# A change to a kernel

A Trainium2 kernel in Tile. Each change is traced through the code before it is run; then its result is given, and at the end why.

## The inputs

From the reference program:

~~~python
D_MODEL = 1024
BATCH = 1
SEQ = 2048
DEPTH = 2
DEC_BATCH = 1
DEC_SEQ = 512
PAST_LEN = 128
HEAD_DIM = 64
N_HEADS = D_MODEL // HEAD_DIM
N_KV_HEADS = N_HEADS // 4
GROUP = N_HEADS // N_KV_HEADS
ATTN_WIDTH = N_HEADS * HEAD_DIM
KV_WIDTH = N_KV_HEADS * HEAD_DIM
ATTN_IN_WIDTH = 2 * ATTN_WIDTH + 2 * KV_WIDTH
WINDOW = 128
BLOCK = 128
NUM_BUCKETS = 32
MAX_DISTANCE = 128
N_FGROUPS = 4
FGROUP_CH = D_MODEL // N_FGROUPS
FOURIER_WIDTH = D_MODEL
RMS_EPS = 1e-6
N_MIXERS = 2
N_ATTN_LAYERS = (DEPTH + 1) // 2
N_FOURIER_LAYERS = DEPTH // 2
kernel_name = "hybrid_window_gqa_fnet_encoder"
_drawn_inputs = setup_inputs
def setup_inputs(seed: int = 0) -> dict:
    key = jax.random.key(seed)
    ks = jax.random.split(key, 12)
    f32 = jnp.float32
    return {
        "x_prompt": jax.random.normal(ks[0], (BATCH, SEQ, D_MODEL), f32),
        "x_sample": jax.random.normal(ks[1], (DEC_BATCH, DEC_SEQ, D_MODEL), f32),
        "rel_bias": 0.5 * jax.random.normal(ks[2], (NUM_BUCKETS, N_HEADS), f32),
        "attn_norm": 1.0 + 0.02 * jax.random.normal(ks[3], (N_ATTN_LAYERS, D_MODEL), f32),
        "attn_w_in": jax.random.normal(ks[4], (N_ATTN_LAYERS, D_MODEL, ATTN_IN_WIDTH), f32) * D_MODEL ** -0.5,
        "attn_w_out": jax.random.normal(ks[5], (N_ATTN_LAYERS, ATTN_WIDTH, D_MODEL), f32) * ATTN_WIDTH ** -0.5,
        "attn_sink": 0.5 * jax.random.normal(ks[6], (N_ATTN_LAYERS, N_HEADS), f32),
        "fourier_norm": 1.0 + 0.02 * jax.random.normal(ks[7], (N_FOURIER_LAYERS, D_MODEL), f32),
        "fourier_w_gate": jax.random.normal(ks[8], (N_FOURIER_LAYERS, D_MODEL, FOURIER_WIDTH), f32) * D_MODEL ** -0.5,
        "fourier_w_out": jax.random.normal(ks[9], (N_FOURIER_LAYERS, FOURIER_WIDTH, D_MODEL), f32) * FOURIER_WIDTH ** -0.5,
        "final_norm": 1.0 + 0.02 * jax.random.normal(ks[10], (D_MODEL,), f32),
    }
def setup_inputs(seed=0):
    import zlib
    import numpy as np
    out = dict(_drawn_inputs(seed))
    spreads = {}
    factors = {'attn_norm': 8.0, 'attn_sink': 8.0, 'fourier_norm': 36.032, 'final_norm': 8.532}
    for name, (base, spread) in spreads.items():
        noise = np.random.default_rng([zlib.crc32(name.encode()), seed]).standard_normal(out[name].shape)
        drawn = base * np.exp(spread * noise) if base else spread * noise
        out[name] = __import__('jax').numpy.asarray(drawn.astype(out[name].dtype))
    for name, factor in factors.items():
        out[name] = (out[name] * factor).astype(out[name].dtype)
    return out
~~~

## The kernel

This version passes the check below. Parts that the changes do not touch are left out, as marked.

~~~python
import math
from collections import namedtuple
from contextlib import ExitStack
import concourse.bass as bass
from concourse import mybir
from concourse.masks import make_identity
from concourse._compat import with_exitstack
F32 = mybir.dt.float32
F32R = mybir.dt.float32r
BF16 = mybir.dt.bfloat16
I32 = mybir.dt.int32
AF = mybir.ActivationFunctionType
ALU = mybir.AluOpType
PSUM = bass.MemoryType.PSUM
ISSUE = mybir.DependencyInfo(mybir.DependencyClass.NoSync, mybir.DependencyReason.DATA)
DRAM = bass.MemoryType.DRAM
P = 128
D = 1024
SEQ = 2048
DEC = 512
T = SEQ + DEC
KD = D // P
# ... lines 23 to 27 left out
LINE = 512
LATE = (8, 9)
AGAIN = (0, 10, 11, 12)
CH = 512
CHUNKS = [(2048, SEQ, T), (0, 0, SEQ), (512, 0, SEQ), (1024, 0, SEQ), (1536, 0, SEQ)]
def f32(ap):
    return ap.bitcast(F32)
# ... lines 35 to 37 left out
):
    nc = tc.nc
    PE, ACT, DVE, POOL, SP = nc.tensor, nc.scalar, nc.vector, nc.gpsimd, nc.sync
    cpool = ctx.enter_context(tc.tile_pool(name="cpool", bufs=1))
    main = ctx.enter_context(tc.tile_pool(name="main", bufs=1))
    xp = ctx.enter_context(tc.tile_pool(name="xp", bufs=1))
    wstack = ctx.enter_context(ExitStack())
    wp = wstack.enter_context(tc.tile_pool(name="wp", bufs=1, side="right"))
    dram = ctx.enter_context(tc.tile_pool(name="dram", bufs=1, space=DRAM))
    pstack = ctx.enter_context(ExitStack())
    banks = [pstack.enter_context(tc.tile_pool(name="psum", bufs=4, space=PSUM))]
    ident = cpool.tile([P, P], F32, name="ident")
    make_identity(nc, ident)
    mhalf = cpool.tile([P, 8], F32, name="mhalf")
    POOL.memset(mhalf, -0.5)
    g0s = cpool.tile([P, KD], F32, name="g0s")
    x1d = dram.tile([T, D], F32, name="x1d")
    s2d = [dram.tile([n, D], F32, name=f"s2d{i}") for i, n in enumerate((SEQ, DEC))]
    odd = dram.tile([3, 2, P, D], F32, name="odd")
    gsd = dram.tile([4, P, D], F32, name="gsd")
    wsd = [dram.tile([P, 2, D], F32R, name=f"wsd{i}") for i in range(28)]
    evd = dram.tile([3, 2, P, D], F32, name="evd")
    sumd = [[dram.tile([P, 2, 512], F32, name=f"sumd{r}_{k}") for k in range(4)] for r in range(2)]
    b21d = [dram.tile([P, 2, 512], F32R, name=f"b21d{k}") for k in range(4)]
    fbd = [dram.tile([P, 2, 512], F32R, name=f"fbd{k}") for k in range(KD)]
# ... lines 63 to 69 stand in the diff
        return main.tile(shape, dtype, align_bytes=LINE, tag="hT", bufs=8, name=name)
    def inv_rms(ss, n, name, place=lambda ins: None):
        inv = main.tile([P, 8], F32, tag="inv", bufs=2, name=name)
# ... lines 73 to 81 stand in the diff
        if late:
            after(load, late)
        last_fetch[0] = load
        return w32
    def load_w(c, n, name, lo_engine=None, late=None, w32=None):
        w = wp.tile([P, 2, D], F32R, align_bytes=LINE, tag="w", bufs=4, name=f"w{name}")
        if c == 1 and n in AGAIN:
            w32 = xtile([P, D], F32, f"w32{name}")
            SP.dma_start(w32, w_in[n])
            ACT.copy(w[:, 0], w32)
            DVE.tensor_tensor(w[:, 1], w32, f32(w[:, 0]), ALU.subtract)
# ... lines 93 to 97 left out
        if w32 is None:
            w32 = fetch_w(n, name, late)
        ACT.copy(w[:, 0], w32)
        if lo_engine is None:
            for i in range(4):
                cs = slice(i * 256, i * 256 + 256)
                POOL.tensor_tensor(w[:, 1, cs], w32[:, cs], f32(w[:, 0, cs]), ALU.subtract)
        else:
            last_low[0] = lo_engine.tensor_tensor(w[:, 1], w32, f32(w[:, 0]), ALU.subtract)
# ... lines 107 to 109 left out
    stage, res_tile, ready, chain, last_fetch, last_low = [], [], {}, {}, [None], [None]
    def after(ins, anchor):
        if anchor is not None:
            tc.add_manual_dep(ins.ins, anchor.ins.name, ISSUE, reason="issue order")
    def seq(engine, ins):
        after(ins, chain.get(engine))
        chain[engine] = ins
        return ins
    def pe(ins):
        return seq(PE, ins) if PE in chain else ins
    def attention_phase():
        with ExitStack() as es:
            ap = es.enter_context(tc.tile_pool(name="attn", bufs=1))
            spsum = es.enter_context(tc.tile_pool(name="spsum", bufs=1, space=PSUM))
            stage.append(lambda name: wp.tile([P, D], F32, align_bytes=LINE, tag="uT", bufs=8, name=name))
            stage.append(lambda name: xtile([P, D], F32, name))
            def stats(c):
                tok, lo_t, hi_t = CHUNKS[c]
                nt = min(640, hi_t - tok) // P
                ss = main.tile([P, 8], F32, tag="ss", bufs=2, name=f"ss{c}")
                xs = []
                def one(i):
                    if i:
                        sq = ACT.activation(xs[i - 1], xs[i - 1], AF.Square, accum_out=ss[:, i - 1 : i])
                        if c > 1:
                            seq(ACT, sq)
                        else:
                            after(sq, last_exp[0])
# ... lines 138 to 159 left out
            def make_h(c, invb, between={}):
# ... lines 161 to 163 left out
                for k in range(KD):
                    if invb is None:
                        if k % 2 == 0:
                            xk2 = wp.tile([P, 2, CH], F32, align_bytes=LINE, tag="uT", bufs=8, name=f"xk{c}_{k}")
# ... lines 168 to 174 left out
                    h = main.tile([P, 2, CH], F32R, align_bytes=LINE, tag="hT", bufs=8, name=f"h{c}_{k}")
                    gk = g0s[:, k : k + 1]
                    hi = ACT.activation(h[:, 0, :], xk[:, :CH], AF.Copy, scale=gk)
                    lo = DVE.scalar_tensor_tensor(h[:, 1, :], xk[:, :CH], gk, f32(h[:, 0, :]), ALU.mult, ALU.subtract)
# ... lines 179 to 198 left out
            for i in range(WARM):
                warm = PE.matmul(ps, idle[:, :P], idle, start=True, stop=True)
                if i == WARM // 2:
                    turned = PE.transpose(gp, g0r, ident[:KD, :KD])
# ... lines 203 to 211 left out
            parts = [(0, 0, 256), (0, 256, 512), (0, 512, 1024), (1, 0, 512), (1, 512, 1024)]
            def piece(i):
                t, c0, c1 = parts[i]
# ... lines 215 to 224 left out
                hi = ACT.copy(w[:, 0, cs], w32[:, cs])
                lo = DVE.tensor_tensor(w[:, 1, cs], w32[:, cs], f32(w[:, 0, cs]), ALU.subtract)
# ... lines 227 to 267 left out
            def kv_proj(c, hs, halo, norms=None, early=None):
                tok, lo_t, hi_t = CHUNKS[c]
                first = tok == lo_t
# ... lines 271 to 286 left out
                def wslice(w, k, c0, n):
                    hi, lo = w[k // 4]
# ... lines 289 to 349 left out
            def qg_proj(c, p, hs, res, invb=None):
# ... lines 351 to 364 left out
                def evac_q():
# ... lines 366 to 368 left out
                    lo = DVE.scalar_tensor_tensor(qab[:, 1], ps, -0.125, f32(qab[:, 0]), ALU.mult, ALU.subtract)
# ... lines 370 to 388 left out
            def attention(c, p, res, uTs):
# ... lines 390 to 392 left out
                def start(behind=None):
# ... lines 394 to 400 left out
                    uT = wp.tile([P, 2, CH], F32R, align_bytes=LINE, tag="uT", bufs=8, name=f"uT{c}_{p}")
# ... lines 402 to 474 left out
                def parts(b):
                    gb, k0, k1 = span(b)
                    for h, ps in enumerate(st.pop(("pt", b))):
                        hi, lo = (st["pts"][:, i, b % 2, k0:k1, :, 64 * h : 64 * h + 64] for i in range(2))
                        seq(ACT, ACT.copy(hi, ps[:, k0:k1]))
                        seq(DVE, DVE.tensor_tensor(lo, ps[:, k0:k1], f32(hi), ALU.subtract))
                def av(b):
# ... lines 482 to 490 left out
                    for n, (kb, at, to) in enumerate(todo):
                        v = vblk[kb][:, g].rearrange("p a d -> p (a d)")
                        for part in range(2):
                            pt = pts[:, part].rearrange("p b k h q -> p (b k) (h q)")[:, at]
                            pe(PE.matmul(
                                to, v, pt, start=n == part == 0, stop=part == 1 and n in (1, len(todo) - 1),
                                skip_group_check=n > 1,
                            ))
                def out_evac(b):
# ... lines 500 to 503 left out
                    uT = st["uT"]
# ... lines 505 to 510 left out
                    s, hi, lo = (t.rearrange("p (b q) -> p b q", b=2) for t in (res["s"][:, cs], uT[:, 0, cs], uT[:, 1, cs]))
# ... lines 512 to 524 left out
            def out_proj(c, uTs):
# ... lines 526 to 528 left out
                def mm(half, k, tiles):
# ... lines 530 to 534 left out
                    hi, lo = st["w", k // 2]
# ... lines 536 to 563 left out
                        DVE.tensor_tensor(xt, xt, st["ps"][i], ALU.add)
# ... lines 565 to 579 left out
            def gate_sums(k):
                rows = []
                def load():
                    for r in (2 * k, 2 * k + 1):
                        t = xtile([P, 2, 512], F32, f"w32g{r}")
                        src = w_gate[:, r // 2, :, (r % 2) * 512 : (r % 2) * 512 + 512]
# ... lines 586 to 597 left out
                def more():
# ... lines 599 to 603 left out
            def out_sums(k):
                rows = []
                def load():
                    for r in (k, k + 4):
                        t = xtile([P, 2, 512], F32, f"w32e{r}")
                        src = w_fout[:, r // 2, :, (r % 2) * 512 : (r % 2) * 512 + 512]
# ... lines 610 to 619 left out
                def split(dst, row, half):
                    src = rows[row][:, half]
# ... lines 622 to 638 left out
            def quarters(place, k):
                t = ready["B", k] = place([P, 2, 512], F32, f"w32B_{k}")
                for half, r in enumerate((2 * k, 2 * k + 1)):
                    after(SP.dma_start(t[:, half], w_gate[half, r // 2, :, (r % 2) * 512 : (r % 2) * 512 + 512]), last_exp[0])
            def ahead():
# ... lines 644 to 646 left out
                def even_odd():
                    t = ready["chan"] = xtile([P, 2, 2, 256], F32R, "chan_sb")
                    src = ready["table"].rearrange("p (a n o) -> p o a n", a=2, o=2)
# ... lines 650 to 677 left out
            for c in range(len(CHUNKS)):
# ... lines 679 to 729 left out
                for n in range(17):
                    new = (at[n // 2], 2 * (n % 2)) if n < 16 else None
# ... lines 732 to 737 left out
                    behind = None
                    if c == 0 and n in (8, 10):
                        fetches[n // 2 + 2]()
                        behind = last_fetch[0]
# ... lines 742 to 746 left out
                    if new:
                        one, two = order
# ... lines 749 to 764 left out
                    if new:
                        for j in range(2):
                            new[0].exps(one, j)
# ... lines 768 to 770 left out
                    if new:
                        if n < 15:
                            for j in range(2):
                                new[0].biased(two, j)
                        while late:
                            late.pop()()
                        new[0].divide(one, 0, False)
                        for j in range(2):
                            new[0].exps(two, j)
                        new[0].divide(one, 1, on_act == one)
                        for j in range(2):
                            new[0].divide(two, j, j and on_act == two)
                    for i in range(quota[2 * n] if n < 15 else 18 - n):
                        (work or op).pop(0)()
# ... lines 785 to 797 left out
                    for i in range(half):
                        (work or op).pop(0)()
                chain.pop(PE)
# ... lines 801 to 806 left out
    def fourier_phase(tail):
        with ExitStack() as es:
            fp = es.enter_context(tc.tile_pool(name="four", bufs=1, reuse_waits="tile"))
            psum2 = es.enter_context(tc.tile_pool(name="psum2", bufs=3, space=PSUM, side="right", reuse_waits="tile"))
            gb = fp.tile([P, D], F32, tag="gb", bufs=1, name="g1b")
            mir = fp.tile([P, 8], I32, name="mir")
            def left(shape, dtype, name):
                return fp.tile(shape, dtype, align_bytes=LINE, tag="L", bufs=20, name=name)
            def right(shape, dtype, name):
                return zp.tile(shape, dtype, align_bytes=LINE, tag="R", bufs=16, name=name)
            ch = ready["chan"]
            def zt(name):
                return right([P, D], F32, name)
            def split(t, src, lo_engine=DVE):
                ACT.copy(t[:, 0], src)
                for cs in (slice(0, 256), slice(256, 512)) if lo_engine is POOL else (slice(0, 512),):
                    lo_engine.tensor_tensor(t[:, 1, cs], src[:, cs], f32(t[:, 0, cs]), ALU.subtract)
                return t[:, 0], t[:, 1]
            def split_T(src, name, flip=False):
                out = []
                for hf in range(2):
                    ps = bank(f"tr{name}_{hf}")
                    for k in range(4):
                        c0 = (hf * 4 + k) * P
                        PE.transpose(ps[:, k * P : (k + 1) * P], src[:, c0 : c0 + P], ident)
                    t = main.tile([P, 2, 512], F32R, align_bytes=LINE, tag="hT", bufs=8, name=f"tT{name}_{hf}")
                    src4 = ps.rearrange("p (k q) -> p k q", k=4)
                    if flip:
                        src4 = src4[:, :, ::-1]
                    hi, lo = (t[:, i].rearrange("p (k q) -> p k q", k=4) for i in range(2))
                    ACT.copy(hi, src4)
                    DVE.tensor_tensor(lo, src4, f32(hi), ALU.subtract)
# ... lines 839 to 844 stand in the diff
                ACT.activation(junk, src, AF.Square, accum_out=ss[:, 0:1])
                return inv_rms(ss, 1, f"inv{name}", place)
            class Pair:
                def __init__(self, n, ts):
                    self.n, self.ts, self.x, self.ps, self.A, self.F, self.S = n, ts, [None, None], {}, {}, {}, {}
# ... lines 850 to 854 left out
                def norms(self, i):
                    xt = self.x[i]
                    inv = sumsq(xt, f"b{self.ts[i]}")
                    after(DVE.scalar_tensor_tensor(xt, xt, inv[:, 0:1], gb, ALU.mult, ALU.mult), last_z[0])
                def turn(self, i, hf):
                    name = f"b{self.ts[i]}_{hf}"
                    ps = bank(f"tr{name}")
                    for k in range(4):
                        c0 = (k * 2 + hf) * P
                        PE.transpose(ps[:, k * P : (k + 1) * P], self.x[i][:, c0 : c0 + P], ident)
                    self.ps[i, hf] = ps
                    if (i, hf) != (1, 0):
                        self.A[i, hf] = self.own(ps, name)
                def own(self, src, name):
                    t = htile([P, 2, 512], F32R, f"tT{name}")
                    ACT.copy(t[:, 0], src)
                    DVE.tensor_tensor(t[:, 1], src, f32(t[:, 0]), ALU.subtract)
                    return t[:, 0], t[:, 1]
                def odd(self):
                    ps = self.ps[1, 1]
                    DVE.scalar_tensor_tensor(ps, ps, -2.0, self.F[1], ALU.mult, ALU.add)
                    self.diff = self.own(ps, f"d{self.n}")
                def sums(self, i):
                    ps, F = self.ps, self.F
                    if i in (1, 4):
                        self.pair = xtile([P, 2, 512], F32, f"s{i}_{self.n}")
                    out = F[i] = self.pair[:, i in (2, 3)]
                    if i % 2:
                        ACT.copy(out, ps[1, 0])
                    a, b, op = {
                        1: lambda: (out, ps[1, 1], ALU.add),
                        2: lambda: (F[1], ps[0, 0], ALU.subtract),
                        3: lambda: (ps[0, 0], out, ALU.subtract),
                        4: lambda: (ps[0, 1], F[2], ALU.subtract),
                    }[i]()
                    DVE.tensor_tensor(out, a, b, op)
                def parts(self, i):
                    self.S[i] = split(left([P, 2, 512], F32R, f"S{i}_{self.n}"), self.F[i])
                def z(self, hf):
                    t = self.ts[0]
                    if hf == 0:
                        self.zs[0] = zt(f"z{t}")
                    ps = bank(f"z{t}_{hf}")
                    for gg in range(2):
                        gs = slice((hf * 2 + gg) * P, (hf * 2 + gg + 1) * P)
# ... lines 900 to 932 left out
            def more():
# ... lines 934 to 938 left out
            def gates(pr, hooks):
# ... lines 940 to 956 left out
                four = range(4)
# ... lines 958 to 979 left out
                prod(W, S[3], wg["T3"], four, False)
# ... lines 981 to 986 left out
                if pr is not pairs[-1]:
                    hook(5)
                prod(W, A[1, 1], wg["N4"], (0, 1), False)
                if pr is pairs[-1]:
# ... lines 991 to 995 left out
            def take(w32, k, place, *names):
                for w, half in sorted(zip(names, range(2))):
# ... lines 998 to 1005 left out
            def radix4(z, name):
                e = zt(f"e{name}")
                tt(e, z[0], z[2], ALU.add)
                tt(z[0], z[0], z[2], ALU.subtract)
                tt(z[2], z[1], z[3], ALU.add)
                tt(z[1], z[1], z[3], ALU.subtract)
                tt(z[3], e, z[2], ALU.subtract)
# ... lines 1013 to 1017 left out
            pairs = [Pair(2 * gi + i // 2, tiles[i : i + 2]) for gi, tiles in enumerate(order) for i in (0, 2)]
# ... lines 1019 to 1024 left out
            for i, s in enumerate(tail):
# ... lines 1026 to 1029 left out
                    second((4, 5).index(i) ^ 1)
                if i in (8, 10):
                    pairs[1].norms((8, 10).index(i) ^ 1)
                if 1 <= i < 9:
                    w, k = split_steps[i - 1]
# ... lines 1035 to 1041 stand in the diff
                pr.turn(1, 1)
                pr.sums(1)
                pr.odd()
            def turns2(pr):
                pr.turn(0, 0)
                pr.sums(2)
                pr.parts(1)
                pr.turn(0, 1)
                pr.sums(4)
                pr.parts(2)
            def turns3(pr):
                pr.parts(4)
            def turns4(pr):
                pr.sums(3)
                pr.parts(3)
# ... lines 1057 to 1068 left out
            for hf in range(2):
                pr.turn(0, hf)
            for hf in range(2):
                pr.z(hf)
# ... lines 1073 to 1075 left out
            pr.parts(1)
            pr.parts(2)
            turns3(pr)
            turns4(pr)
            more()
            more()
# ... lines 1082 to 1084 left out
            for n, pr in enumerate(pairs[:-1]):
# ... lines 1086 to 1103 left out
            def gated(name, r, place):
                s2 = place([P, D], F32, f"s2{name}_{r[0]}")
                src, off = (s2d[0], 0) if r[0] < SEQ else (s2d[1], SEQ)
# ... lines 1107 to 1114 left out
            def halves_of(name, gr, gs, hf):
                out = []
                for i, g in enumerate((gr, gs)):
                    if g is not None:
                        t = main.tile([P, 2, 512], F32R, align_bytes=LINE, tag="hT", bufs=8, name=f"g{name}_{hf}_{i}")
                        gv = g[:, hf * 512 : hf * 512 + 512]
                        ACT.copy(t[:, 0], gv)
                        DVE.tensor_tensor(t[:, 1], gv, f32(t[:, 0]), ALU.subtract)
# ... lines 1123 to 1125 left out
            def position(name, tab, gr, gs, tiles, loads=None, parts=None, between=None, later=None):
                s2s, tb = loads or position_loads(name, tab, tiles)
                cs, sn, ns = [(tb[:, 2 * i], tb[:, 2 * i + 1]) for i in range(3)]
                bp = bank(f"B{name}")
                us = [zt(f"u{name}_{i}") for i in range(len(tiles))]
                for hf in range(2):
                    if hf and between:
                        between()
                    ts = parts[hf] if parts and parts[hf] else halves_of(name, gr, gs, hf)
                    def acc(out, tabs, c0, n):
                        for i, (w, t) in enumerate(zip(tabs, ts)):
                            v = [
                                t[:, part].rearrange("p (g c) -> p g c", g=2)[:, :, c0 : c0 + n]
# ... lines 1139 to 1141 left out
                    a = bank(f"A{name}_{hf}")[:, :260].rearrange("p (g c) -> p g c", g=2)
                    acc(a, (cs, ns), 0, 130)
                    b = bp[:, hf * 256 : hf * 256 + 256].rearrange("p (g c) -> p g c", g=2)
                    acc(b, (sn, cs), P, P)
                    uv = [u.rearrange("p (g c) -> p g c", g=4)[:, 2 * hf : 2 * hf + 2] for u in us]
                    ACT.copy(uv[0][:, :, 0 : P + 1], a[:, :, 0 : P + 1])
                    re, im = uv[0][:, :, 1:P], b[:, :, 1:P]
                    for v in uv[1:]:
                        ACT.copy(v[:, :, 0 : P + 1 : P], a[:, :, 0 : P + 1 : P])
                        DVE.tensor_tensor(v[:, :, 1:P], re, im, ALU.add)
                        DVE.tensor_tensor(v[:, :, P + 1 : 256], re, im, ALU.subtract)
                    DVE.tensor_tensor(uv[0][:, :, P + 1 : 256], re, im, ALU.add)
                    last_b[0] = DVE.tensor_tensor(re, re, im, ALU.subtract)
                for u, s2 in zip(us, s2s):
                    if later is None:
                        DVE.tensor_tensor(u, u, s2, ALU.mult)
                    else:
                        later.append(lambda u=u, s2=s2: after(DVE.tensor_tensor(u, u, s2, ALU.mult), last_c[0]))
                return list(zip(us, tiles))
# ... lines 1161 to 1163 left out
            def normed(x2, r):
                inv = sumsq(x2, f"f{r[0]}")
                after(DVE.scalar_tensor_tensor(x2, x2, inv[:, 0:1], gfb, ALU.mult, ALU.mult), last_b[0])
# ... lines 1167 to 1170 left out
                return x2
            def finish(uT, r):
                r0 = r[0]
                x2 = residual(r)
# ... lines 1175 to 1200 stand in the diff
                def sums(self, i):
# ... lines 1202 to 1208 stand in the diff
                        1: lambda: (out, ps[1, 1], ALU.add),
                        2: lambda: (F[1], ps[0, 0], ALU.subtract),
                        3: lambda: (ps[0, 0], out, ALU.subtract),
                        4: lambda: (ps[0, 1], F[2], ALU.subtract),
                    }[i]()
                    DVE.tensor_tensor(out, a, b, op)
# ... lines 1215 to 1227 stand in the diff
                    self.own(1, 1)
                def products(self, hooks, last=False):
                    A, S, four = self.A, self.S, range(4)
                    (xa, xb), q = self.x2, (slice(0, 512), slice(512, 1024))
# ... lines 1232 to 1235 left out
                    prod(W, A[0, 0], wo[0:4], four, True)
                    add(xa, 0, W)
                    hooks[0]()
                    prod(Z, S[1], ft["T1"], four, True)
                    add(xb, 1, Z)
                    def third():
                        prod(W, S[2], ft["T2"], four, False)
                        add(xa, 1, W)
                    hooks[1](third)
                    prod(Z, S[4], wo[12:16], four, False)
                    add(xa, 1, Z)
                    X = psum2.tile([P, 512], F32, tag="acc", name=f"Xo{self.n}")
                    prod(X, A[0, 1], wo[4:8], four, True)
                    add(xa, 0, X)
                    hooks[2]()
                    if not last:
                        normed(xa, self.us[0][1])
                    else:
                        ya, yb = zt("ya"), zt("yb")
                        turned = DVE.tensor_tensor(ya, xa, gfb, ALU.mult)
                        inv = sumsq(xa, "fa", lambda ins: after(ins, turned))
                        scaled = ACT.activation(ya, ya, AF.Copy, scale=inv[:, 0:1])
                        SP.dma_start(out_rows(self.us[0][1]), ya)
                    prod(W, S[3], ft["T3"], four, False)
                    add(xb, 1, W)
                    if not last:
                        prod(W, A[1, 1], ft["N4"], four, False)
                        add(xb, 0, W)
                        normed(xb, self.us[1][1])
                        return
                    ss = main.tile([P, 8], F32, tag="ss", bufs=2, name="ssl")
# ... lines 1267 to 1269 left out
                    def weigh(cs, prev):
                        ins = DVE.tensor_tensor(yb[:, cs], xb[:, cs], gfb[:, cs], ALU.mult)
                        after(ins, prev)
                        return ins
                    after(square(q[1], 0), scaled)
                    add(xb, 0, W)
                    prev = None
                    for half in range(2):
                        cs = slice(half * 256, half * 256 + 256)
                        V = bank(f"Vo{half}")[:, :256]
                        prod(V, A[1, 1], [(w[0][:, cs], w[1][:, cs]) for w in ft["N4"]], four, True)
                        prev = DVE.tensor_tensor(xb[:, cs], xb[:, cs], V, ALU.add)
                        square(cs, 1 + half)
                        if not half:
                            prev = weigh(q[1], prev)
                            sums = DVE.tensor_scalar(ss[:, 0:1], ss[:, 0:1], 1.0 / D, EPS, ALU.mult, ALU.add)
                            after(sums, prev)
                        else:
                            after(prev, sums)
                    mean = DVE.scalar_tensor_tensor(ss[:, 1:2], ss[:, 1:2], 1.0 / D, ss[:, 0:1], ALU.mult, ALU.add)
                    after(mean, prev)
                    weigh(slice(0, 256), mean)
                    inv = main.tile([P, 8], F32, tag="inv", bufs=2, name="invl")
                    DVE.scalar_tensor_tensor(inv[:, 0:1], ss[:, 2:3], 1.0 / D, ss[:, 1:2], ALU.mult, ALU.add)
                    POOL.tensor_tensor(inv[:, 0:1], inv[:, 0:1], mhalf[:, 0:1], ALU.pow)
                    out = out_rows(self.us[1][1])
                    for i, on_act in ((0, False), (3, True), (2, False), (1, False)):
                        cs = slice(i * 256, i * 256 + 256)
# ... lines 1298 to 1310 left out
            def pair(k1, R, base):
                if k1 == 0 or 2 * k1 == R:
                    return [(base + k1, R, None)]
                return [(base + k1, R, None), (base + R - k1, R, k1 if R == 16 else 0)]
            pend = []
# ... lines 1316 to 1323 stand in the diff
            def sample(k1, ids, g_place, s2_places, tb_place):
                name, tiles = f"s{k1}", pair(k1, 4, SEQ)
                gl = []
                for i, place in zip(ids, g_place):
                    g = place([P, D], F32, f"gl{i}")
# ... lines 1329 to 1331 left out
                s2s = [gated(name, r, place) for r, place in zip(tiles, s2_places)]
                return name, 4 * k1, gl[0], gl[1] if len(gl) > 1 else None, tiles, (s2s, tb)
            POOL.dma_start(mir, mirror)
            first, early, wo, w32f, products = [], [], [], [], []
            def f_load(k):
                if k < 4:
                    w32f.append(None)
                    for kk in range(2):
                        t = left([P, 2, 512], F32R, f"wo{2 * k + kk}")
                        SP.dma_start(f32(t), f32(fbd[2 * k + kk]))
                        wo.append((t[:, 0], t[:, 1]))
# ... lines 1343 to 1345 left out
            def f_split(k):
                for kk in range(2):
                    t = left([P, 2, 512], F32R, f"wo{2 * k + kk}")
                    src = w32f[k][:, kk]
                    tc.keep_in_program_order(ACT.copy(t[:, 0], src))
                    DVE.tensor_tensor(t[:, 1], src, f32(t[:, 0]), ALU.subtract)
                    wo.append((t[:, 0], t[:, 1]))
            def turn_first(i):
                u, r = first[i]
                pend.append((split_T(u, f"u{r[0]}", r[2] is not None), r))
            one = sample(1, (2, 3), (xtile, xtile), (xtile, left), htile)
            gates(pairs[-1], {
                0: [lambda: f_load(0)],
                1: [lambda: f_load(1), lambda: early.append(sample(0, (0,), (left,), (xtile,), left))],
                2: [lambda: f_load(2), lambda: early.append(sample(2, (1,), (left,), (xtile,), left))],
                3: [lambda: first.extend(position(*one, later=products)), lambda: f_load(3)],
                4: [lambda: [f() for f in products], lambda: f_load(4)],
                5: [lambda: turn_first(0), lambda: f_load(5)],
                6: [lambda: turn_first(1)],
            })
            new = position(*early[0])
            f_split(4)
            new += position(*early[1])
            f_split(5)
            for k in (6, 7):
                f_load(k)
            for k in (6, 7):
                f_split(k)
            finish(*pend.pop(0))
            new = [(split_T(u, f"u{r[0]}", r[2] is not None), r) for u, r in new]
            finish(*pend.pop(0))
            pend += new
            G = {}
            w0, w2 = [], []
            for i, l in enumerate((w0, w2)):
                for a in range(3):
                    t = zt(f"ev{a}_{i}")
                    SP.dma_start(t, evd[a, i])
                    l.append(t)
                l.append(kept[i])
            A, S = ALU.add, ALU.subtract
# ... lines 1387 to 1389 left out
                tt(a, a, b, S)
                return n, a
            def emit(*ks):
                step(*((f"p{k1}", k1, *G[k1], pair(k1, 16, 0)) for k1 in ks))
            e, g4r = pm(w0[0], w0[2], "e0")
# ... lines 1395 to 1400 stand in the diff
            g2r = zt("g2r")
            DVE.scalar_tensor_tensor(g2r, df, c2, w2[0], ALU.mult, A)
            DVE.scalar_tensor_tensor(w2[0], df, -c2, w2[0], ALU.mult, A)
            g2s = zt("g2s")
# ... lines 1405 to 1409 left out
            for a in range(4):
                for i, l in enumerate((pc, qs)):
# ... lines 1412 to 1437 left out
            g5s, g3s = pm(o1c, e1s, "g5s")
            G[1], G[7], G[3], G[5] = (g1r, g1s), (g7r, g7s), (g3r, g3s), (g5r, g5s)
            for k1 in (7, 3, 5):
                for t, g in zip(god[k1], G[k1]):
                    ACT.dma_start(t, g)
# ... lines 1443 to 1449 stand in the diff
            def reads(k1):
                gl = [zt(f"go{k1}_{i}") for i in range(2)]
                for hf in range(2):
                    cs = slice(hf * 512, hf * 512 + 512)
                    for g, src in zip(gl, god[k1]):
                        SP.dma_start(g[:, cs], src[:, cs])
                return gl, table(f"p{k1}", k1, left)
            nxt = {"r": (G[1], table("p1", 1, left))}
            for k1, k2 in ((1, 7), (7, 3), (3, 5), (5, None)):
                name, tiles = f"p{k1}", pair(k1, 16, 0)
                gl, tb = nxt["r"]
                def split_g():
                    nxt["s"] = [gated(name, r, place) for r, place in zip(tiles, (xtile, left))]
# ... lines 1463 to 1465 left out
                def transform(third):
                    if not ft["N4"]:
                        f_sums("N4", left)
                    nxt["o"] = Outs(k1, position(name, k1, *gl, tiles, (nxt["s"], tb), nxt["p"], third))
                def turns():
                    nxt["o"].operands()
                    nxt["o"].load()
                    if k2:
                        nxt["r"] = reads(k2)
                o.products((split_g, transform, turns))
# ... lines 1476 to 1480 left out
    half, exact = 16, 8
# ... lines 1482 to 1484 left out
def constants():
# ... lines 1486 to 1491 left out
    def parts(a):
        m, e = np.frexp(a)
        hi = np.ldexp(np.round(m * 4096.0) / 4096.0, e)
        return hi.astype(np.float32), (a - hi).astype(np.float32)
# ... lines 1496 to 1498 left out
    chan = np.stack([h.reshape(2, P, 256) for h in parts(f)])
# ... lines 1500 to 1509 left out
def layout(x_prompt, x_sample, rel_bias, attn_norm, attn_w_in, attn_w_out, attn_sink,
# ... lines 1511 to 1520 left out
    def halves(a):
# ... lines 1522 to 1551 left out
~~~

## The check

Each version is built for the chip and then run in the instruction-level simulator with its race detector on. The run must end, and the outputs must be finite and agree with the reference within bounds. A version can fail by a data race, a semaphore race, a deadlock, NaN or inf, wrong values, a read of memory that it has not written, or a refusal by the build. The simulator fills memory that was never written with NaN and refuses most reads of bytes that still belong to an earlier tile. Tile gives a tile its slot at its first write; tiles of one tag take their slots in the order in which the code first writes them, while other ready work may be reordered; a deadlock over slots is found when the kernel is built.

## Change 1, to the kernel above

~~~diff
--- before.py
+++ after.py
@@ -63,7 +63,28 @@
     ftd = {w: [dram.tile([P, 2, 512], F32R, name=f"f{w}d{k}") for k in range(4)] for w in ("T1", "T2", "T3", "N4")}
     god = {k1: [dram.tile([P, D], F32, name=f"god{k1}_{i}") for i in range(2)] for k1 in (7, 3, 5)}
     def bank(name):
+        if ring:
+            return ring[0][:, slot()]
         return banks[-1].tile([P, 512], F32, tag="bank", name=name)
+    ring, used = [], [0]
+    def slot():
+        used[0] += 1
+        return (used[0] - 1) % 5
+    def half_turns(tiles):
+        views = []
+        for src in tiles:
+            a, b = sorted((slot(), slot()))
+            two = ring[0][:, a : b + 1 : b - a]
+            views.append(two.rearrange("p h (k q) -> p k h q", k=KD))
+            for k in range(KD):
+                for h in range(2):
+                    hp = slice(64 * h, 64 * h + 64)
+                    seq("turns", PE.transpose(
+                        two[:, h, 64 * k : 64 * k + 64], src[hp, k * P : (k + 1) * P], ident[hp, hp]
+                    ))
+        return views
+    def quarters(t):
+        return t.rearrange("p (k h q) -> p k h q", k=4, h=2)
     def xtile(shape, dtype, name):
         return xp.tile(shape, dtype, align_bytes=LINE, tag="x", bufs=4, name=name)
     def htile(shape, dtype, name):
@@ -73,9 +94,11 @@
         place(DVE.tensor_scalar(inv[:, :n], ss[:, :n], 1.0 / D, EPS, ALU.mult, ALU.add))
         POOL.tensor_tensor(inv[:, :n], inv[:, :n], mhalf[:, :n], ALU.pow)
         return inv
-    def matmul3(out, a, b, start, stop, more=False):
+    def matmul3(out, a, b, start, stop, more=False, behind=None):
         for i, j in ((0, 0), (0, 1), (1, 0)):
-            pe(PE.matmul(out, a[i], b[j], start=start and i + j == 0, stop=stop and i == 1, skip_group_check=more))
+            ins = pe(PE.matmul(out, a[i], b[j], start=start and i + j == 0, stop=stop and i == 1, skip_group_check=more))
+            after(ins, behind)
+        return ins
     def fetch_w(n, name, late=None):
         w32 = stage[late is not None or n > 19 or n in (6, 7, 18, 19)](f"w32{name}")
         load = SP.dma_start(w32, w_in[n] if n < 20 else w_out[(n - 20) // 4, (n - 20) % 4])
@@ -839,6 +862,20 @@
                     for k in range(4):
                         out.append((t[:, 0, k * P : (k + 1) * P], t[:, 1, k * P : (k + 1) * P]))
                 return out
+            def turned(us):
+                out = [[] for u in us]
+                views = half_turns([u for u, r in us])
+                for hf in range(2):
+                    for (u, r), v, parts in zip(us, views, out):
+                        t = main.tile([P, 2, 512], F32R, align_bytes=LINE, tag="hT", bufs=8, name=f"tTu{r[0]}_{hf}")
+                        src = v[:, 4 * hf : 4 * hf + 4]
+                        if r[2] is not None:
+                            src = src[:, :, ::-1, ::-1]
+                        hi, lo = (quarters(t[:, i]) for i in range(2))
+                        ACT.copy(hi, src)
+                        DVE.tensor_tensor(lo, src, f32(hi), ALU.subtract)
+                        parts += [(t[:, 0, k * P : (k + 1) * P], t[:, 1, k * P : (k + 1) * P]) for k in range(4)]
+                return [(parts, r) for parts, (u, r) in zip(out, us)]
             def sumsq(src, name, place=lambda ins: None):
                 ss = main.tile([P, 8], F32, tag="ss", bufs=2, name=f"ss{name}")
                 junk = fp.tile([P, 512], F32, tag="c12", bufs=1, name=f"jk{name}").bitcast(BF16)
@@ -1035,7 +1072,8 @@
                     take(ready[w, k], k, left, *{"T": ("T2", "T1"), "B": ("B11", "B22")}[w])
             wstack.close()
             pstack.close()
-            banks.append(es.enter_context(tc.tile_pool(name="psum3", bufs=5, space=PSUM, reuse_waits="tile")))
+            p3 = es.enter_context(ExitStack())
+            banks.append(p3.enter_context(tc.tile_pool(name="psum3", bufs=5, space=PSUM, reuse_waits="tile")))
             zp = es.enter_context(tc.tile_pool(name="zp", bufs=1, side="right", reuse_waits="tile"))
             def turns1(pr):
                 pr.turn(1, 0)
@@ -1175,26 +1213,26 @@
                 for half in range(2):
                     ps = psum2.tile([P, 512], F32, tag="acc", name=f"fo{r0}_{half}")
                     for k in range(KD):
-                        matmul3(ps, uT[k], wo[half * KD + k], k == 0, k == KD - 1)
+                        end = matmul3(
+                            ps, uT[k], wo[half * KD + k], k == 0, k == KD - 1, behind=None if half or k else chain.get("turns")
+                        )
                     xs = x2[:, half * 512 : half * 512 + 512]
                     DVE.tensor_tensor(xs, xs, ps, ALU.add)
                 normed(x2, r)
+                return end
             class Outs:
                 def __init__(self, k1, us):
                     self.n, self.us, self.ps, self.A, self.F, self.S, self.x2 = k1, us, {}, {}, {}, {}, None
                 def load(self):
                     self.x2 = [residual(r) for u, r in self.us]
-                def turn(self, i, hf):
-                    u, r = self.us[i]
-                    ps = bank(f"tr{self.n}_{i}{hf}")
-                    for k in range(4):
-                        c0 = (hf * 4 + k) * P
-                        PE.transpose(ps[:, k * P : (k + 1) * P], u[:, c0 : c0 + P], ident)
-                    v = ps.rearrange("p (k q) -> p k q", k=4)
-                    self.ps[i, hf] = v[:, :, ::-1] if r[2] is not None else v
+                def turns(self):
+                    for i, v in enumerate(half_turns([u for u, r in self.us])):
+                        for hf in range(2):
+                            src = v[:, 4 * hf : 4 * hf + 4]
+                            self.ps[i, hf] = src[:, :, ::-1, ::-1] if self.us[i][1][2] is not None else src
                 def own(self, i, hf):
                     t = htile([P, 2, 512], F32R, f"tT{self.n}_{i}{hf}")
-                    hi, lo = (t[:, j].rearrange("p (k q) -> p k q", k=4) for j in range(2))
+                    hi, lo = (quarters(t[:, j]) for j in range(2))
                     ACT.copy(hi, self.ps[i, hf])
                     DVE.tensor_tensor(lo, self.ps[i, hf], f32(hi), ALU.subtract)
                     self.A[i, hf] = t[:, 0], t[:, 1]
@@ -1202,7 +1240,7 @@
                     ps, F = self.ps, self.F
                     if i in (1, 4):
                         self.pair = left([P, 2, 512], F32, f"F{i}_{self.n}")
-                    out = F[i] = self.pair[:, i in (2, 3)].rearrange("p (k q) -> p k q", k=4)
+                    out = F[i] = quarters(self.pair[:, i in (2, 3)])
                     if i % 2:
                         ACT.copy(out, ps[1, 0])
                     a, b, op = {
@@ -1215,13 +1253,10 @@
                     t = (right if i < 3 else htile)([P, 2, 512], F32R, f"S{i}_{self.n}")
                     self.S[i] = split(t, self.pair[:, i in (2, 3)])
                 def operands(self):
-                    self.turn(0, 0)
+                    self.turns()
                     self.own(0, 0)
-                    self.turn(1, 0)
-                    self.turn(1, 1)
                     self.sums(1)
                     self.sums(2)
-                    self.turn(0, 1)
                     self.sums(4)
                     self.own(0, 1)
                     self.sums(3)
@@ -1316,8 +1351,8 @@
             def step(*positions):
                 new = [t for p in positions for t in position(*p)]
                 if pend:
-                    finish(*pend.pop(0))
-                new = [(split_T(u, f"u{r[0]}", r[2] is not None), r) for u, r in new]
+                    chain["turns"] = finish(*pend.pop(0))
+                new = turned(new)
                 for f in pend:
                     finish(*f)
                 pend[:] = new
@@ -1395,6 +1430,9 @@
             f, g4s = pm(w0[1], w0[3], "f0")
             r0, r8 = pm(e, f, "r0")
             G[0], G[8], G[4] = (r0, None), (r8, None), (g4r, g4s)
+            p3.close()
+            psum4 = es.enter_context(tc.tile_pool(name="psum4", bufs=1, space=PSUM, reuse_waits="tile"))
+            ring.append(psum4.tile([P, 5, 512], F32, name="ring"))
             emit(0, 8)
             c2 = math.sqrt(0.5)
             sm, df = pm(w2[1], w2[3], "sm")
@@ -1443,7 +1481,7 @@
             o = Outs(6, position("p6", 6, *G[6], pair(6, 16, 0), None, p6))
             f_sums("T1", right)
             f_sums("T2", right)
-            finish(*pend.pop(0))
+            chain["turns"] = finish(*pend.pop(0))
             o.operands()
             finish(*pend.pop(0))
             o.load()
~~~

### Trace

1. Hunks in diff order.
- `bank` returns `ring[0][:, slot()]` once `ring` is filled; `slot` counts mod 5. `half_turns` makes 64-row transposes into two banks per source. `quarters` is a view.
- `matmul3` gains `behind` and returns its last instruction.
- `turned` replaces `split_T` in `step` (hT tiles, bufs 8).
- psum3 moves under its own stack `p3`.
- `finish` passes `behind` and returns `end`. `Outs.turn` becomes `turns`; `own`, `sums` and `operands` follow.
- `step` sets `chain["turns"]`.
- `p3.close()`, then psum4 with one `[P, 5, 512]` tile, before `emit(0, 8)`.
- One late `finish` also sets `chain["turns"]`.

2. Names. `ring` and `after` are bound after closures that use them but before any call. The attention phase's own `def quarters(place, k)` is local there, so the Fourier code reaches the new one. `turned` inside `products` is a local of that method; `step` sees the function. These resolve on the printed lines.

3. PSUM space and lifetime. psum2 holds 3 banks on the right; psum3 held 5. The ring is 5·512·4 = 10240 bytes a partition, exactly 5 banks, so 8 in all. At `p3.close()` the last `bank` tiles come from `position(*early[..])` and `split_T`, and their reads are above in program order. Later code gets the ring's banks only through `bank` and `half_turns`. The ring tile's first write must await release of all five old banks, and those releases need nothing later in the code. zp, opened after psum3, is SBUF, so psum3 is the newest printed left-side PSUM pool.

4. Shape arithmetic. For `a, b = sorted((slot(), slot()))`, slots (1,2) give slice `1:3:1`, two entries; (3,4) give `3:5:1`; a wrap (4,0) gives `0:5:4`, entries 0 and 4. Each bank gets columns 64k to 64k+63, k = 0..7, all 512. The view is `[P, 8, 2, 64]`; `v[:, 4*hf : 4*hf+4]` is `[P, 4, 2, 64]`, matching `quarters(t[:, i])`. Element (k,h,q) lands at 128k+64h+q, which is token 64h+q of channel block k: the old layout. Flipped, h becomes 1−h and q becomes 63−q, so token 127−(64h+q), again the old reversal. `sums` uses this shape for `out`, `ps` and `F`, while `split` reads the plain pair, still in the usual order.

5. Legal operands? A transpose takes `src[hp, ...]` `[64, 128]` and `ident[hp, hp]` `[64, 64]`, both starting at partition 0 or both at 64; output is `[128, 64]` fp32 in one bank. Block 64..127 of the identity is itself an identity. Evacuation has three free dimensions. A single instruction may read several PSUM banks on trn2, as the Trainium skill's page of advanced details and errata says. Each `tensor_tensor` here has one PSUM input: `(out, ps[1, 1])`, `(F[1], ps[0, 0])`, `(ps[0, 0], out)`, `(ps[0, 1], F[2])`, and `lo` from `src` and SBUF `hi`.

6. Do the two row tiles collide? The Trainium skill's PSUM page says writes from different row tiles must not meet in one bank and quadrant. Rows 0–63 write `two[:, 0]`, rows 64–127 write `two[:, 1]`, which are different banks; the second source uses two further slots. So for two sources four distinct banks are open. When a later user takes a bank, its former contents have been read by ACT and DVE, and those reads both follow the PE writes and precede the new write. No row-tile pair stays unordered.

7. Is a bank overwritten before it is read? Take `emit(0, 8)`: position 0 uses B=0, A=1, A=2; position 8 uses B=3, A=4, A=0. Slot 0's old B is read before in program order, so the rewrite is an ordered WAR. Then `turned` takes (1,2) and (3,4). A middle trip, a paired position, starts at 0: B=0, A=1, A=2, then turns (3,4) and (0,1). Turns of four sources would need eight slots and clobber; `emit(0, 8)` has single tiles and other `pair` results have two. The remaining `emit` calls are partly in left-out lines; the two `pend.pop(0)` calls around `o.operands()` fit two entries.

8. Products. Hook 2 uses four slots in `turns`; the transform before uses three. Could W or Z be a bank held across these? Their lines are left out; printed X uses psum2, and nothing printed puts W or Z in the ring. At the last trip `V = bank(...)` takes two slots with no turns open.

9. ACT and DVE in one bank pair. In `turned`, ACT copies hf=1 while DVE may read hf=0, now from the same two banks. That would be a read-read collision on silicon if unordered. Ring accesses belong to one tensor, and Tile's bank tracker serializes any same-bank pair of two engines within a tensor. The strided two-bank view can at worst be treated as wider, giving extra waits. PE transposes of the next source are covered likewise.

10. Can the chain deadlock? In `step`: `chain["turns"] = finish(...)`, first transpose after that `end`, each transpose after the previous, and later `finish` calls begin behind the last transpose. Every edge points back in program order. An iteration's `half or k` test adds the edge to three first matmuls only. hT count at `turned`: the remaining pend entry holds 2 tiles, new ones 4, so 6 of 8; the position's tiles and the first pend entry's are released by earlier code. No slot need points forward. In `operands`, the transposes move ahead but take no hT, and the printed `own`, `sums` order stays, so the later allocations keep theirs.

11. Stale accumulation bits? Transposes do not accumulate into sums, and the next matmul group in a slot starts with its own first flag. `bp`'s second half starts in the same bank after the first half's group is complete, unchanged. All columns read from the turned banks were written by the 16 transposes of that source.

12. Weighing. The riskiest access is the 64-row transposes into a shared ring; `two[:, h, ...]` closes it by keeping row halves in separate banks, and the ring's single tensor lets tracking order reuse. Residual doubt lies in left-out `emit` calls and the W, Z lines. The forecast is that the version passes.

Verdict before the run: it passes the check (chance of passing: 77 in 100).

### Result

The version passed the check.

## Why change 1 passed

A near version failed with a data race:

~~~text
PsumBankConflict: PSUM bank conflict (core 0): PE WRITE(tru2048_1_15557) and the earlier PE WRITE(tru2048_1_15557) both use PSUM bank 1, partitions 0-31, and nothing orders them: the earlier instruction is PE instruction #8555 and engine PE is only synchronized with PE instructions through #8544. PSUM collision: two Tensor Engine matmuls from different row tiles (stationary operands at SBUF partitions 64 and 0, tiling mode 64x128) write the same PSUM bank quadrant (partitions 0-127 and 0-127) without ordering. The PE array runs different row tiles of one tiling mode concurrently; on trn2 this is NRT error 1004 (PSUM_COLLISION) at 4 or more fp32 columns per matmul and silently wrong sums at 1 [cut]
~~~

From that version to this one (the hunks that bear on the fault; 7 others are left out):

~~~diff
--- before.py
+++ after.py
@@ -64,5 +64,26 @@
     god = {k1: [dram.tile([P, D], F32, name=f"god{k1}_{i}") for i in range(2)] for k1 in (7, 3, 5)}
     def bank(name):
+        if ring:
+            return ring[0][:, slot()]
         return banks[-1].tile([P, 512], F32, tag="bank", name=name)
+    ring, used = [], [0]
+    def slot():
+        used[0] += 1
+        return (used[0] - 1) % 5
+    def half_turns(tiles):
+        views = []
+        for src in tiles:
+            a, b = sorted((slot(), slot()))
+            two = ring[0][:, a : b + 1 : b - a]
+            views.append(two.rearrange("p h (k q) -> p k h q", k=KD))
+            for k in range(KD):
+                for h in range(2):
+                    hp = slice(64 * h, 64 * h + 64)
+                    seq("turns", PE.transpose(
+                        two[:, h, 64 * k : 64 * k + 64], src[hp, k * P : (k + 1) * P], ident[hp, hp]
+                    ))
+        return views
+    def quarters(t):
+        return t.rearrange("p (k h q) -> p k h q", k=4, h=2)
     def xtile(shape, dtype, name):
         return xp.tile(shape, dtype, align_bytes=LINE, tag="x", bufs=4, name=name)
@@ -823,23 +846,11 @@
                     lo_engine.tensor_tensor(t[:, 1, cs], src[:, cs], f32(t[:, 0, cs]), ALU.subtract)
                 return t[:, 0], t[:, 1]
-            def half_turns(four):
-                prev = None
-                for pair in ((0, 1), (2, 3), (1, 0), (3, 2)):
+            def split_T(src, name, flip=False):
+                out = []
+                for hf in range(2):
+                    ps = bank(f"tr{name}_{hf}")
                     for k in range(4):
-                        for h, (ps, src, hf) in enumerate(four[i] for i in pair):
-                            hp, c0, q0 = slice(64 * h, 64 * h + 64), (hf * 4 + k) * P, k * P + 64 * h
-                            ins = PE.transpose(ps[:, q0 : q0 + 64], src[hp, c0 : c0 + P], ident[hp, hp])
-                            after(ins, prev)
-                            prev = ins
-            def turned(u, r, halves=None):
-                name, flip, out = f"u{r[0]}", r[2] is not None, []
-                for hf in range(2):
-                    if halves:
-                        ps = halves[hf]
-                    else:
-                        ps = bank(f"tr{name}_{hf}")
-                        for k in range(4):
-                            c0 = (hf * 4 + k) * P
-                            PE.transpose(ps[:, k * P : (k + 1) * P], u[:, c0 : c0 + P], ident)
+                        c0 = (hf * 4 + k) * P
+                        PE.transpose(ps[:, k * P : (k + 1) * P], src[:, c0 : c0 + P], ident)
                     t = main.tile([P, 2, 512], F32R, align_bytes=LINE, tag="hT", bufs=8, name=f"tT{name}_{hf}")
                     src4 = ps.rearrange("p (k q) -> p k q", k=4)
@@ -851,9 +862,19 @@
                     for k in range(4):
                         out.append((t[:, 0, k * P : (k + 1) * P], t[:, 1, k * P : (k + 1) * P]))
-                return out, r
-            def turned_two(two):
-                four = [(bank(f"tru{r[0]}_{hf}"), u, hf) for u, r in two for hf in range(2)]
-                half_turns(four)
-                return [turned(u, r, [f[0] for f in four[2 * i : 2 * i + 2]]) for i, (u, r) in enumerate(two)]
+                return out
+            def turned(us):
+                out = [[] for u in us]
+                views = half_turns([u for u, r in us])
+                for hf in range(2):
+                    for (u, r), v, parts in zip(us, views, out):
+                        t = main.tile([P, 2, 512], F32R, align_bytes=LINE, tag="hT", bufs=8, name=f"tTu{r[0]}_{hf}")
+                        src = v[:, 4 * hf : 4 * hf + 4]
+                        if r[2] is not None:
+                            src = src[:, :, ::-1, ::-1]
+                        hi, lo = (quarters(t[:, i]) for i in range(2))
+                        ACT.copy(hi, src)
+                        DVE.tensor_tensor(lo, src, f32(hi), ALU.subtract)
+                        parts += [(t[:, 0, k * P : (k + 1) * P], t[:, 1, k * P : (k + 1) * P]) for k in range(4)]
+                return [(parts, r) for parts, (u, r) in zip(out, us)]
             def sumsq(src, name, place=lambda ins: None):
                 ss = main.tile([P, 8], F32, tag="ss", bufs=2, name=f"ss{name}")
@@ -1202,15 +1227,11 @@
                     self.x2 = [residual(r) for u, r in self.us]
                 def turns(self):
-                    four = []
-                    for i, hf in ((0, 0), (1, 0), (1, 1), (0, 1)):
-                        u, r = self.us[i]
-                        ps = bank(f"tr{self.n}_{i}{hf}")
-                        four.append((ps, u, hf))
-                        v = ps.rearrange("p (k q) -> p k q", k=4)
-                        self.ps[i, hf] = v[:, :, ::-1] if r[2] is not None else v
-                    half_turns(four)
+                    for i, v in enumerate(half_turns([u for u, r in self.us])):
+                        for hf in range(2):
+                            src = v[:, 4 * hf : 4 * hf + 4]
+                            self.ps[i, hf] = src[:, :, ::-1, ::-1] if self.us[i][1][2] is not None else src
                 def own(self, i, hf):
                     t = htile([P, 2, 512], F32R, f"tT{self.n}_{i}{hf}")
-                    hi, lo = (t[:, j].rearrange("p (k q) -> p k q", k=4) for j in range(2))
+                    hi, lo = (quarters(t[:, j]) for j in range(2))
                     ACT.copy(hi, self.ps[i, hf])
                     DVE.tensor_tensor(lo, self.ps[i, hf], f32(hi), ALU.subtract)
@@ -1386,5 +1408,5 @@
                 f_split(k)
             finish(*pend.pop(0))
-            new = turned_two(new)
+            new = [(split_T(u, f"u{r[0]}", r[2] is not None), r) for u, r in new]
             finish(*pend.pop(0))
             pend += new
@@ -1409,4 +1431,7 @@
             r0, r8 = pm(e, f, "r0")
             G[0], G[8], G[4] = (r0, None), (r8, None), (g4r, g4s)
+            p3.close()
+            psum4 = es.enter_context(tc.tile_pool(name="psum4", bufs=1, space=PSUM, reuse_waits="tile"))
+            ring.append(psum4.tile([P, 5, 512], F32, name="ring"))
             emit(0, 8)
             c2 = math.sqrt(0.5)
~~~

The riskiest place is the 64-row transpose. The rule comes from the PSUM skill page and from the message: two PE row tiles of one tiling mode must not write one bank's quadrant without ordering.

The near version broke it. Its `half_turns` ran the rounds `((0, 1), (2, 3), (1, 0), (3, 2))`, so bank index 1, `tru2048_1`, took rows 64–127 in the first round and rows 0–63 in the third. `q0` kept the columns apart, but the clash is per bank and quadrant. `after(ins, prev)` gave issue order only. The message names that tile twice, operands at partitions 64 and 0, with PE synchronized only through #8544, before #8555.

Here `two[:, h, 64 * k : 64 * k + 64]` gives each row half its own bank, which the 16 transposes of a source respect. Two sources take four of the five slots. Before a slot is written again, ACT, DVE or both have read it; those reads waited for the old write and the new write waits for them. The call that failed (r[0] = 2048) now uses `split_T` with full 128-row transposes, and `half_turns` runs only after the ring exists.

The trace in hindsight. Step 6 decided it: row halves go to different banks and reuse passes through reads. The recount agrees: 5·512·4 = 10240 bytes; `emit(0, 8)` takes slots 0, 1, 2, 3, 4, 0, then (1,2) and (3,4); hT holds 2 + 4 = 6 of 8.

Step 7 left later `emit` calls open and step 8 the places of W and Z, both on left-out lines; the pass shows no conflict there in the simulator. Step 11 leaned on unprinted start flags and on "Transposes do not accumulate into sums", which the skill page states whatever the `first_mm` flag only for 1- and 2-byte elements. Step 9 rests on Tile's bank tracking within a tensor. A chip run: not run.

To carry over. When a transpose is cut into row tiles, list for each PSUM bank which row tiles write it between two evacuations. Disjoint columns and issue-order edges do not separate two row tiles of one tiling mode in one bank and quadrant; separate banks do.
